# A change to a kernel

A Trainium2 kernel in Tile. Each change is traced through the code before it is run; then its result is given, and at the end why.

## The inputs

From the reference program:

~~~python
D_MODEL = 1024
BATCH = 1
SEQ = 512
DEPTH = 2
HEAD_DIM = 64
SWA_Q_HEADS = 8
SWA_KV_HEADS = 2
SWA_G = SWA_Q_HEADS // SWA_KV_HEADS
DSA_Q_HEADS = 8
DSA_KV_HEADS = 1
DSA_G = DSA_Q_HEADS // DSA_KV_HEADS
IDX_HEADS = 8
IDX_DIM = 32
TOPK_MAX = 256
WINDOW = 128
BLOCK = 128
ROPE_THETA = 10000.0
PLE_DIM = 256
MIX_WIDTH = (SWA_Q_HEADS + DSA_Q_HEADS) * HEAD_DIM
D_FF = -(-(8 * D_MODEL) // (3 * 256)) * 256
DN_ALPHA = (2 * DEPTH) ** 0.25
DN_BETA = (8 * DEPTH) ** -0.25
LN_EPS = 1e-5
NEG = -1e30
IN_SIZES = (SWA_Q_HEADS * HEAD_DIM, SWA_KV_HEADS * HEAD_DIM, SWA_KV_HEADS * HEAD_DIM,
            DSA_Q_HEADS * HEAD_DIM, DSA_KV_HEADS * HEAD_DIM, DSA_KV_HEADS * HEAD_DIM,
            IDX_HEADS * IDX_DIM, IDX_DIM, IDX_HEADS)
IN_COLS = sum(IN_SIZES)
kernel_name = "hymba_swa_sink_dsa_deepnorm_ple"
_drawn_inputs = setup_inputs
def setup_inputs(seed: int = 0) -> dict:
    key = jax.random.key(seed)
    ks = jax.random.split(key, 20)
    nrm = lambda k, shape, scale: jax.random.normal(k, shape, jnp.float32) * scale
    L = DEPTH
    offs = jax.random.randint(ks[2], (BATCH, 1), 0, 1024)
    positions = (offs + jnp.arange(SEQ)[None, :]).astype(jnp.int32)
    return {
        "x": nrm(ks[0], (BATCH, SEQ, D_MODEL), 1.0),
        "p": nrm(ks[1], (DEPTH, BATCH, SEQ, PLE_DIM), 1.0),
        "positions": positions,
        "ln_in_g": 1.0 + nrm(ks[3], (D_MODEL,), 0.02),
        "ln_in_b": nrm(ks[4], (D_MODEL,), 0.02),
        "w_in": nrm(ks[5], (L, D_MODEL, IN_COLS), D_MODEL ** -0.5),
        "attn_sinks": nrm(ks[6], (L, SWA_Q_HEADS), 0.5),
        "idx_k_g": 1.0 + nrm(ks[7], (L, IDX_DIM), 0.02),
        "idx_k_b": nrm(ks[8], (L, IDX_DIM), 0.02),
        "w_o": nrm(ks[9], (L, MIX_WIDTH, D_MODEL), DN_BETA * MIX_WIDTH ** -0.5),
        "ln1_g": 1.0 + nrm(ks[10], (L, D_MODEL), 0.02),
        "ln1_b": nrm(ks[11], (L, D_MODEL), 0.02),
        "w_gu": nrm(ks[12], (L, D_MODEL, 2 * D_FF), D_MODEL ** -0.5),
        "w_down": nrm(ks[13], (L, D_FF, D_MODEL), DN_BETA * D_FF ** -0.5),
        "w_pg": nrm(ks[14], (L, D_MODEL, D_MODEL), D_MODEL ** -0.5),
        "w_pp": nrm(ks[15], (L, PLE_DIM, D_MODEL), DN_BETA * PLE_DIM ** -0.5),
        "ln2_g": 1.0 + nrm(ks[16], (L, D_MODEL), 0.02),
        "ln2_b": nrm(ks[17], (L, D_MODEL), 0.02),
    }
def setup_inputs(seed=0):
    import zlib
    import numpy as np
    out = dict(_drawn_inputs(seed))
    spreads = {}
    factors = {'ln_in_g': 2.79, 'attn_sinks': 22.689, 'idx_k_g': 8.0, 'idx_k_b': 8.0, 'ln_in_b': 2.898}
    for name, (base, spread) in spreads.items():
        noise = np.random.default_rng([zlib.crc32(name.encode()), seed]).standard_normal(out[name].shape)
        drawn = base * np.exp(spread * noise) if base else spread * noise
        out[name] = __import__('jax').numpy.asarray(drawn.astype(out[name].dtype))
    for name, factor in factors.items():
        out[name] = (out[name] * factor).astype(out[name].dtype)
    return out
~~~

## The kernel

This version passes the check below.

~~~python
import math
from contextlib import ExitStack
import numpy as np
import concourse.bass as bass
import concourse.tile as tile
from concourse import mybir
from concourse._compat import with_exitstack
F32 = mybir.dt.float32
F32R = mybir.dt.float32r
I32 = mybir.dt.int32
AF = mybir.ActivationFunctionType
OP = mybir.AluOpType
L = 2
S = 512
D = 1024
NT = S // 128
KT = D // 128
HD = 64
NH = 8
IH = 8
ID = 32
TOPK = 128
FF = 2816
PD = 256
EPS = 1e-5
ALPHA = (2 * L) ** 0.25
NEG = -1e30
TAKEN = -3e38
THETA = 10000.0
QA, KA, QB, KB, QI, NIN = 0, 512, 768, 1280, 1408, 1704
NSLOT, NTMP = 28, 12
D_GI, D_K, D_Q, AHEAD = 8.0, 7.0, 7.0, 2
IDX_PACE, NSTART, R_MAIN, R_TOP = 1.2, 2, 0.6, 2e-3
QS = [("a", 0), ("a", 1), ("b", 0), ("b", 1)]
class Order:
    def __init__(self):
        self.now = 0.0
        self.held = []
    def later(self, delay, fn):
        self.held.append((self.now + delay, fn))
    def tick(self, cost):
        self.now += cost
        while self.held and self.held[0][0] <= self.now:
            self.held.pop(0)[1]()
    def flush(self):
        while self.held:
            self.held.pop(0)[1]()
    def run(self, *streams):
        live = [[0.0, n, g, r] for n, (g, r) in enumerate(streams)]
        while live:
            live.sort(key=lambda e: e[:2])
            for e in live:
                try:
                    c = next(e[2])
                except StopIteration:
                    live.remove(e)
                    break
                if c is not None:
                    c, pace = c if isinstance(c, tuple) else (c, c)
                    e[0] += pace / e[3]
                    self.tick(c)
                    break
            else:
                assert self.held, "every stream waits"
                self.held.pop(0)[1]()
@with_exitstack
def hybrid_kernel(ctx: ExitStack, tc: tile.TileContext, x, p, positions, ln_in_g, ln_in_b, w_in,
                  attn_sinks, idx_k_g, idx_k_b, w_o, ln1_g, ln1_b, w_gu, w_down, w_pg, w_pp,
                  ln2_g, ln2_b, inv_freq, out):
    nc = tc.nc
    PE, V, A, G, SP = nc.tensor, nc.vector, nc.scalar, nc.gpsimd, nc.sync
    const = ctx.enter_context(tc.tile_pool(name="const", bufs=1))
    wst = ctx.enter_context(tc.tile_pool(name="wst", bufs=3))
    wsp = ctx.enter_context(tc.tile_pool(name="wsp", bufs=5))
    slots = ctx.enter_context(tc.tile_pool(name="slots", bufs=NSLOT))
    tmp = ctx.enter_context(tc.tile_pool(name="tmp", bufs=NTMP))
    small = ctx.enter_context(tc.tile_pool(name="small", bufs=6))
    psum = ctx.enter_context(tc.tile_pool(name="psum", bufs=1, space=bass.MemoryType.PSUM))
    order = Order()
    def bank(tag, bufs, dt=F32):
        return psum.tile([128, 512], dt, name=tag, tag=tag, bufs=bufs)
    def acc():
        return bank("acc", 4)
    def slot(dt=F32R):
        return slots.tile([128, 512], dt, name="slot", tag="slot")
    def t2k(dt=F32):
        return tmp.tile([128, 512], dt, name="t2k", tag="t2k")
    def sm(n, name):
        return small.tile([128, n], F32, name=name, tag=name)
    def bcast_row(dst, src_ap, off, n):
        SP.dma_start(dst, bass.AP(tensor=src_ap.tensor, offset=src_ap.offset + off, ap=[[0, 128], [1, n]]))
    xt = []
    for t in range(NT):
        a = const.tile([128, D], F32, name=f"x{t}")
        SP.dma_start(a, x[0, t * 128:(t + 1) * 128, :])
        xt.append(a)
    gb = {}
    def load_gb(key, g_ap, b_ap, off):
        g_t = const.tile([128, D], F32, name="lng", tag="lng")
        b_t = const.tile([128, D], F32, name="lnb", tag="lnb")
        bcast_row(g_t, g_ap, off, D)
        bcast_row(b_t, b_ap, off, D)
        gb[key] = (g_t, b_t)
    load_gb("in", ln_in_g, ln_in_b, 0)
    wq = []
    def plan(a, *cols, extra=False):
        wq.append((a, cols, extra))
    def rows(w, k, a, c0, c1):
        return w[k * 128:(k + a) * 128, c0:c1]
    GROUPS = ((0, 6), (6, FF // 256))
    for l in range(L):
        for k in range(0, KT, 2):
            plan(2, rows(w_in[l], k, 2, QI, NIN))
        for k in range(0, KT, 2):
            plan(2, rows(w_in[l], k, 2, KA, KA + 256), rows(w_in[l], k, 2, KB, KB + 128))
        for c in (QA, QA + 256, QB, QB + 256):
            for k in range(0, KT, 4):
                plan(4, rows(w_in[l], k, 4, c, c + 256))
        for k0 in (0, 4):
            for h in range(2):
                for k in range(k0, k0 + 4, 2):
                    plan(2, rows(w_o[l], k, 2, h * 512, (h + 1) * 512))
        for lo, hi in GROUPS:
            for f in range(lo, hi):
                for c in (f * 256, FF + f * 256):
                    for k in range(0, KT, 4):
                        plan(4, rows(w_gu[l], k, 4, c, c + 256))
            for h in range(2):
                for f in range(lo, hi):
                    plan(2, rows(w_down[l], 2 * f, 2, h * 512, (h + 1) * 512))
        for h in range(2):
            for k in range(0, KT, 2):
                plan(2, rows(w_pg[l], k, 2, h * 512, (h + 1) * 512), extra=h == 1)
            plan(2, rows(w_pp[l], 0, 2, h * 512, (h + 1) * 512), extra=h == 1)
    wst_live, w_live = {}, {}
    W_AHEAD, ST_AHEAD = 5, 3
    wpos = dict(dma=0, split=0, use=0, room=W_AHEAD)
    def w_pump():
        while True:
            go = False
            if wpos["dma"] < len(wq) and wpos["dma"] < wpos["split"] + ST_AHEAD:
                a, cols, _ = wq[wpos["dma"]]
                n = sum(ap.shape[1] for ap in cols)
                st = wst.tile([128, 1024], F32, name="wst", tag="wst")
                sv = st[:, :a * n].rearrange("p (a n) -> p a n", a=a)
                o = 0
                for ap in cols:
                    SP.dma_start(sv[:, :, o:o + ap.shape[1]], ap.rearrange("(a p) n -> p a n", p=128))
                    o += ap.shape[1]
                wst_live[wpos["dma"]] = st
                wpos["dma"] += 1
                go = True
            if wpos["split"] < wpos["dma"] and (wpos["room"] or wq[wpos["split"]][2]):
                i = wpos["split"]
                a, cols, extra = wq[i]
                n = sum(ap.shape[1] for ap in cols)
                st = wst_live.pop(i)
                if extra:
                    w = [[slot() for _ in range(a)] for _ in range(2)]
                    for k in range(a):
                        A.copy(w[0][k], st[:, k * n:(k + 1) * n])
                        V.tensor_tensor(w[1][k], st[:, k * n:(k + 1) * n], w[0][k], OP.subtract)
                    w_live[i] = w
                else:
                    wpos["room"] -= 1
                    w = wsp.tile([128, 2, 1024], F32R, name="wsp", tag="wsp")
                    A.copy(w[:, 0, :a * n], st[:, :a * n])
                    G.tensor_tensor(w[:, 1, :a * n], st[:, :a * n], w[:, 0, :a * n], OP.subtract)
                    w = w[:, :, :a * n].rearrange("p s (a n) -> p s a n", a=a)
                    w_live[i] = [[w[:, r, k] for k in range(a)] for r in range(2)]
                wpos["split"] += 1
                go = True
            if not go:
                return
    def w_take():
        i = wpos["use"]
        wpos["use"] += 1
        assert i in w_live, (i, wpos)
        return w_live.pop(i)
    def w_rel():
        wpos["room"] += 1
        w_pump()
    w_pump()
    def mm3(o, sh, sl, mh, ml, start, stop):
        PE.matmul(o, sh, mh, start=start, stop=False)
        PE.matmul(o, sh, ml, start=False, stop=False)
        PE.matmul(o, sl, mh, start=False, stop=stop)
    jp = const.tile([128, 128], I32, name="jp")
    G.iota(jp, pattern=[[1, 128]], base=0, channel_multiplier=-1)
    idf = const.tile([128, 128], F32, name="idf")
    V.tensor_scalar(idf, jp, 0.0, None, op0=OP.is_equal)
    idr = const.tile([128, 128], F32R, name="idr")
    V.tensor_copy(idr, idf)
    causal = const.tile([128, S], F32, name="causal")
    G.memset(causal[:, :S - 128], 0.0)
    V.tensor_scalar(causal[:, S - 128:], jp, 0.0, NEG, op0=OP.is_gt, op1=OP.mult)
    win = const.tile([128, 256], F32, name="win")
    V.tensor_scalar(win[:, :128], jp, 0.0, NEG, op0=OP.is_le, op1=OP.mult)
    V.tensor_copy(win[:, 128:], causal[:, S - 128:])
    sink = const.tile([128, L, NH], F32, name="sink")
    bcast_row(sink.rearrange("p a b -> p (a b)"), attn_sinks, 0, L * NH)
    ikg = const.tile([128, L, ID], F32, name="ikg")
    ikb = const.tile([128, L, ID], F32, name="ikb")
    bcast_row(ikg.rearrange("p a b -> p (a b)"), idx_k_g, 0, L * ID)
    bcast_row(ikb.rearrange("p a b -> p (a b)"), idx_k_b, 0, L * ID)
    def rstd_of(var, n=1):
        v = sm(1, "lnv")
        s = sm(1, "lns")
        t = sm(1, "lnt")
        V.tensor_scalar(v, var, EPS, None, op0=OP.add)
        V.tensor_scalar(t.bitcast(I32), v.bitcast(I32), 1, None, op0=OP.logical_shift_right)
        V.tensor_scalar(s.bitcast(I32), t.bitcast(I32), -1.0, float(0x5F3759DF), op0=OP.mult, op1=OP.add)
        for _ in range(3):
            V.scalar_tensor_tensor(t, s, s, v, op0=OP.mult, op1=OP.mult)
            V.tensor_scalar(t, t, -0.5, 1.5, op0=OP.mult, op1=OP.add)
            V.tensor_tensor(s, s, t, OP.mult)
        return s
    stats = {}
    def ln_stats(t, h):
        if h == 0:
            stats[t] = small.tile([128, 2, 6], F32, name="bst", tag="bst")
        V.bn_stats(stats[t][:, h, :], xt[t][:, h * 512:(h + 1) * 512])
    def ln_apply(t, key):
        g_t, b_t = gb[key]
        mv = sm(2, "bmv")
        V.bn_aggr(mv, stats.pop(t))
        rs = rstd_of(mv[:, 1:2])
        nm = sm(1, "lnm")
        V.scalar_tensor_tensor(nm, mv[:, 0:1], -1.0, rs, op0=OP.mult, op1=OP.mult)
        c = slice(512, D)
        A.activation(xt[t][:, c], xt[t][:, c], AF.Identity, bias=nm, scale=rs)
        c = slice(0, 512)
        V.scalar_tensor_tensor(xt[t][:, c], xt[t][:, c], mv[:, 0:1], g_t[:, c], op0=OP.subtract, op1=OP.mult)
        V.scalar_tensor_tensor(xt[t][:, c], xt[t][:, c], rs, b_t[:, c], op0=OP.mult, op1=OP.add)
        c = slice(512, D)
        V.tensor_tensor(xt[t][:, c], xt[t][:, c], g_t[:, c], OP.mult)
        G.tensor_tensor(xt[t][:, c], xt[t][:, c], b_t[:, c], OP.add)
    fh = const.tile([128, KT, S], F32R, name="fh")
    fl = const.tile([128, KT, S], F32R, name="fl")
    def to_features(t):
        ts = slice(t * 128, (t + 1) * 128)
        for j in range(KT // 4):
            ps = bank("tp", 2)
            for i in range(4):
                k = 4 * j + i
                PE.transpose(ps[:, i * 128:(i + 1) * 128], xt[t][:, k * 128:(k + 1) * 128], idf)
            pv = ps.rearrange("p (a n) -> p a n", a=4)
            A.copy(fh[:, 4 * j:4 * j + 4, ts], pv)
            V.tensor_tensor(fl[:, 4 * j:4 * j + 4, ts], pv, fh[:, 4 * j:4 * j + 4, ts], OP.subtract)
    for t in range(NT):
        for h in range(2):
            ln_stats(t, h)
        ln_apply(t, "in")
    posi = const.tile([128, NT], I32, name="posi")
    SP.dma_start(posi, bass.AP(tensor=positions.tensor, offset=positions.offset, ap=[[1, 128], [128, NT]]))
    invf = const.tile([128, 48], F32, name="invf")
    bcast_row(invf, inv_freq, 0, 48)
    posf = const.tile([128, NT], F32, name="posf")
    V.tensor_copy(posf, posi)
    cos64 = const.tile([128, NT, 64], F32, name="cos64")
    sin64 = const.tile([128, NT, 64], F32, name="sin64")
    cos32 = const.tile([128, NT, 32], F32, name="cos32")
    sin32 = const.tile([128, NT, 32], F32, name="sin32")
    def split_bits(v, bits):
        e = math.floor(math.log2(abs(v)))
        q = 2.0 ** (e - bits + 1)
        return math.floor(v / q) * q
    def rotary():
        n = NT * 48
        ang, kk, aa = t2k(), t2k(), t2k()
        a3 = ang[:, :n].rearrange("p (t f) -> p t f", t=NT)
        V.tensor_tensor(a3, posf[:, :, None].to_broadcast([128, NT, 48]),
                        invf[:, None, :].to_broadcast([128, NT, 48]), OP.mult)
        magic = 1.5 * 2.0 ** 23
        for period, bits, terms in ((2 * math.pi * 4096, 7, 6), (2 * math.pi, 11, 4)):
            V.tensor_scalar(kk[:, :n], ang[:, :n], 1.0 / period, magic, op0=OP.mult, op1=OP.add)
            V.tensor_scalar(kk[:, :n], kk[:, :n], magic, None, op0=OP.subtract)
            rest = period
            for i in range(terms):
                c = split_bits(rest, bits) if i < terms - 1 else float(np.float32(rest))
                rest -= c
                V.scalar_tensor_tensor(ang[:, :n], kk[:, :n], -c, ang[:, :n], op0=OP.mult, op1=OP.add)
        lim = 3.1415925
        V.tensor_scalar(ang[:, :n], ang[:, :n], lim, -lim, op0=OP.min, op1=OP.max)
        V.tensor_scalar(kk[:, :n], ang[:, :n], -1.0, None, op0=OP.mult)
        V.tensor_tensor(kk[:, :n], kk[:, :n], ang[:, :n], OP.max)
        V.tensor_scalar(kk[:, :n], kk[:, :n], -1.0, math.pi / 2, op0=OP.mult, op1=OP.add)
        A.activation(aa[:, :n], ang[:, :n], AF.Sin)
        A.activation(kk[:, :n], kk[:, :n], AF.Sin)
        s3 = aa[:, :n].rearrange("p (t f) -> p t f", t=NT)
        c3 = kk[:, :n].rearrange("p (t f) -> p t f", t=NT)
        for c_t, s_t, f0, h in ((cos64, sin64, 0, 32), (cos32, sin32, 32, 16)):
            V.tensor_copy(c_t[:, :, :h], c3[:, :, f0:f0 + h])
            V.tensor_copy(c_t[:, :, h:], c3[:, :, f0:f0 + h])
            V.tensor_copy(s_t[:, :, h:], s3[:, :, f0:f0 + h])
            V.tensor_scalar(s_t[:, :, :h], s3[:, :, f0:f0 + h], -1.0, None, op0=OP.mult)
    rotary()
    def rope(src, t, n, d, hi, lo, dup):
        h = d // 2
        c_t, s_t = (cos64, sin64) if d == 64 else (cos32, sin32)
        t1 = t2k()[:, :n * d].rearrange("p (n d) -> p n d", n=n)
        t2 = t2k()[:, :n * d].rearrange("p (n d) -> p n d", n=n)
        V.tensor_tensor(t1, src, c_t[:, t, None, :].to_broadcast([128, n, d]), OP.mult)
        V.tensor_tensor(t2[:, :, :h], src[:, :, h:], s_t[:, t, None, :h].to_broadcast([128, n, h]), OP.mult)
        V.tensor_tensor(t2[:, :, h:], src[:, :, :h], s_t[:, t, None, h:].to_broadcast([128, n, h]), OP.mult)
        G.tensor_tensor(t1, t1, t2, OP.add)
        s = t1 if dup == 1 else t1[:, :, None, :].to_broadcast([128, n, dup, d])
        A.copy(hi, s)
        G.tensor_tensor(lo, s, hi, OP.subtract)
    def turn(dst, src, n):
        ps = bank("tp", 2, F32R)
        for i in range(n):
            PE.transpose(ps[:, i * 128:(i + 1) * 128], src[:, i * 128:(i + 1) * 128], idr)
        A.copy(dst, ps[:, :n * 128])
    ALL = ((0, 1), (2, 3))
    TAIL = ((0, 1), (2,), (3,))
    def tok(t):
        return slice(t * 128, (t + 1) * 128)
    def from_f(t, k):
        return fh[:, k, tok(t)], fl[:, k, tok(t)]
    def take(n):
        return [w_take() for _ in range(n)]
    def project(ws, n, blocks, lhs, done, last, nk=KT):
        a = nk // len(ws)
        ps = [acc() for _ in blocks]
        for k in range(nk):
            wh, wl = (ws[k // a][r][k % a] for r in range(2))
            for i, t in enumerate(blocks):
                xh, xl = lhs(t, k)
                mm3(ps[i][:, :n], xh, xl, wh, wl, k == 0, k == nk - 1)
            if last and k % a == a - 1:
                w_rel()
            yield 3 * len(blocks) * 0.218 * n / 512
        for i, t in enumerate(blocks):
            done(t, ps[i])
    for l in range(L):
        kT = {(c, s): slot() for c in range(3) for s in range(2)}
        kiT = slot()
        qiT, qT, work, wi, vt, ma = {}, {}, {}, {}, {}, {}
        ready = set()
        def gi_out(t, ps):
            st, mv = sm(6, "kst6"), sm(2, "kmv")
            V.bn_stats(st, ps[:, 256:288])
            V.bn_aggr(mv, st)
            rs = rstd_of(mv[:, 1:2])
            kn = sm(ID, "kn")
            V.scalar_tensor_tensor(kn, ps[:, 256:288], mv[:, 0:1], ikg[:, l], op0=OP.subtract, op1=OP.mult)
            V.scalar_tensor_tensor(kn, kn, rs, ikb[:, l], op0=OP.mult, op1=OP.add)
            ks = slot()
            iv = ks[:, :128].rearrange("p (s u d) -> p s u d", s=2, u=2)
            rope(kn[:, None, :], t, 1, ID, iv[:, None, 0], iv[:, None, 1], 2)
            qs = []
            if t > 0:
                wi[t] = small.tile([128, IH], F32, name="wi", tag="wi", bufs=4)
                V.tensor_scalar(wi[t], ps[:, 288:296], IH ** -0.5 * ID ** -0.5, None, op0=OP.mult)
                qs = [slot(), slot()]
                r1 = ps[:, :256].rearrange("p (n d) -> p n d", n=IH)
                for j in range(2):
                    qv = qs[j].rearrange("p (n u s d) -> p n u s d", n=4, u=2, s=2)
                    rope(r1[:, 4 * j:4 * j + 4], t, 4, ID, qv[:, :, :, 0], qv[:, :, :, 1], 2)
            def turns():
                turn(kiT[:, tok(t)], ks, 1)
                for j, q in enumerate(qs):
                    qiT[t, j] = slot()
                    turn(qiT[t, j], q, 4)
                ready.add(("i", t))
                order.tick(0.6)
            order.later(D_GI, turns)
        def kv_out(t, ps):
            vt[t] = slot(F32)
            G.memset(vt[t][:, :448], 0.0)
            kss = []
            for c0, n, o in ((0, 2, 0), (2, 1, 256)):
                ks = slot()
                kv = ks[:, :n * 256].rearrange("p (n s u d) -> p n s u d", n=n, s=2, u=2)
                rope(ps[:, o:o + n * 64].rearrange("p (n d) -> p n d", n=n), t, n, HD, kv[:, :, 0], kv[:, :, 1], 2)
                for i in range(n):
                    v = o + (n + i) * 64
                    A.copy(vt[t][:, 64 + 128 * (c0 + i):128 * (c0 + i + 1)], ps[:, v:v + 64])
                kss.append((c0, n, ks))
            def turns():
                for c0, n, ks in kss:
                    pt = bank("tp", 2, F32R)
                    for i in range(2 * n):
                        PE.transpose(pt[:, i * 128:(i + 1) * 128], ks[:, i * 128:(i + 1) * 128], idr)
                    for i in range(2 * n):
                        A.copy(kT[c0 + i // 2, i % 2][:, tok(t)], pt[:, i * 128:(i + 1) * 128])
                ready.add(("k", t))
                order.tick(0.4)
            order.later(D_K, turns)
        def q_out(kind, g):
            def f(t, ps):
                qs = slot()
                qv = qs.rearrange("p (n s d) -> p n s d", n=4, s=2)
                rope(ps[:, :256].rearrange("p (n d) -> p n d", n=4), t, 4, HD, qv[:, :, 0], qv[:, :, 1], 1)
                def turns():
                    qo = slot()
                    turn(qo, qs, 4)
                    qT[kind, t, g] = qo
                    ready.add((kind, t, g))
                    order.tick(0.3)
                order.later(D_Q, turns)
            return f
        def wait(*keys):
            while not all(k in ready for k in keys):
                yield None
        def index():
            for t in range(1, NT):
                yield from wait(*[("i", b) for b in range(t + 1)])
                nk = (t + 1) * 128
                work[t] = const.tile([128, nk], F32, name=f"work{t}", tag=f"work{t}")
                for h in range(IH):
                    ps = bank("sc", 2)
                    PE.matmul(ps[:, :nk], qiT[t, h // 4][:, (h % 4) * 128:(h % 4 + 1) * 128], kiT[:, :nk],
                              start=True, stop=True)
                    r = t2k()
                    A.activation(r[:, :nk], ps[:, :nk], AF.Relu)
                    V.scalar_tensor_tensor(work[t], r[:, :nk], wi[t][:, h:h + 1],
                                           causal[:, S - nk:] if h == 0 else work[t], op0=OP.mult, op1=OP.add)
                    yield 0.22 * nk / 512, IDX_PACE
                ready.add(("w", t))
        def topk():
            for t in range(1, NT):
                yield from wait(("w", t))
                w = work[t]
                for _ in range(TOPK // 8):
                    m8 = sm(8, "m8")
                    V.max(m8, w)
                    V.match_replace(w, m8, w, TAKEN)
                    yield 1e-3
                V.tensor_scalar(w, w, TAKEN / 2, NEG, op0=OP.is_gt, op1=OP.mult)
                ready.add(("s", t))
        def scores(kind, t, g, st):
            if kind == "a":
                k0, nk, c = max(0, t - 1) * 128, (256 if t else 128), g
                mask = win if t else win[:, 128:]
                yield from wait((kind, t, g), *[("k", b) for b in range(max(2, t + 1))])
            else:
                k0, nk, c = 0, (t + 1) * 128, 2
                yield from wait((kind, t, g), *[("k", b) for b in range(max(2, t + 1))], *[("s", t)] * (t > 0))
                mask = work[t] if t else causal[:, S - 128:]
            nn = max(nk, 256)
            per = 512 // nn
            mx, ng, sums = sm(4, "mx"), sm(4, "ng"), sm(4, "sums")
            es = []
            for j in range(4):
                if j % per == 0:
                    ps, e = bank("sc", 2), t2k()
                o = j % per * nn
                for s in range(2):
                    PE.matmul(ps[:, o:o + nn], qT[kind, t, g][:, j * 128:(j + 1) * 128], kT[c, s][:, k0:k0 + nn],
                              start=(s == 0), stop=(s == 1))
                es.append(e[:, o:o + nk])
                V.tensor_tensor_reduce(es[j], ps[:, o:o + nk], mask, HD ** -0.5, -3e38, op0=OP.add, op1=OP.max,
                                       accum_out=mx[:, j:j + 1])
                yield 0.44 * nn / 512
            if kind == "a":
                sk = sink[:, l, 4 * g:4 * g + 4]
                V.tensor_tensor(mx, mx, sk, OP.max)
            V.tensor_scalar(ng, mx, -1.0, None, op0=OP.mult)
            for j in range(4):
                A.activation(es[j], es[j], AF.Exp, bias=ng[:, j:j + 1], scale=1.0, accum_out=sums[:, j:j + 1])
            if kind == "a":
                ek = sm(4, "ek")
                V.tensor_tensor(ek, sk, ng, OP.add)
                A.activation(ek, ek, AF.Exp)
                V.tensor_tensor(sums, sums, ek, OP.add)
            V.reciprocal(sums, sums)
            rb = small.tile([128, 256], F32, name="rb", tag="rb", bufs=3)
            V.tensor_copy(rb.rearrange("p (j d) -> p j d", j=4), sums[:, :, None].to_broadcast([128, 4, 64]))
            st.extend([es, rb, k0 // 128, nk // 128])
        def values(kind, t, g, st):
            es, rb, b0, nb = st
            c = g if kind == "a" else 2
            o = acc()[:, :256].rearrange("p (a n) -> p a n", a=2)
            pts = {}
            if kind == "b":
                yield from wait("x read")
            def pv(b):
                for u in range(2):
                    f = 64 + 128 * c - 64 * u
                    PE.matmul(o, vt[b0 + b][:, f:f + 128], pts[b][:, u], start=b == 0 and u == 0,
                              stop=b == nb - 1 and u == 1)
            for b in range(nb):
                ps = bank("tp", 2)
                for j in range(4):
                    PE.transpose(ps[:, j * 128:(j + 1) * 128], es[j][:, b * 128:(b + 1) * 128], idf)
                pt = t2k()
                A.copy(pt, ps)
                pts[b] = pt.rearrange("p (a u n) -> p u a n", a=2, u=2)
                yield 0.44
                if b:
                    pv(b - 1)
                    yield 0.87
            pr = bank("tp", 2)
            for a in range(2):
                PE.transpose(pr[:, a * 128:(a + 1) * 128], rb[:, a * 128:(a + 1) * 128], idf)
            tt = t2k()
            rr, of = (tt[:, i * 256:(i + 1) * 256].rearrange("p (a n) -> p a n", a=2) for i in range(2))
            A.copy(rr, pr[:, :256].rearrange("p (a n) -> p a n", a=2))
            yield 0.44
            pv(nb - 1)
            yield 0.87
            V.tensor_tensor(of, o, rr, OP.mult)
            if kind == "a":
                m = ma[t, g] = slot().rearrange("p (s a n) -> p s a n", s=2, a=2)
                hi, lo = m[:, 0], m[:, 1]
            else:
                k = 4 + 2 * g
                hi, lo = fh[:, k:k + 2, tok(t)], fl[:, k:k + 2, tok(t)]
            A.copy(hi, of)
            G.tensor_tensor(lo, of, hi, OP.subtract)
            ready.add(("m" + kind, t, g))
        units = [("a", t, g) for g in range(2) for t in range(NT)] + [("b", t, g) for t in range(NT) for g in range(2)]
        def attention():
            st = {}
            for i in range(len(units) + AHEAD):
                gs = []
                if i < len(units):
                    st[i] = []
                    gs.append(scores(*units[i], st[i]))
                if i >= AHEAD:
                    gs.append(values(*units[i - AHEAD], st.pop(i - AHEAD)))
                while gs:
                    none = True
                    for g in list(gs):
                        try:
                            c = next(g)
                        except StopIteration:
                            gs.remove(g)
                            none = False
                            continue
                        if c is not None:
                            none = False
                            yield c
                    if none:
                        yield None
        def res_out(h, scale, norm=None, stat=False):
            c = slice(h * 512, (h + 1) * 512)
            def f(t, ps):
                if scale is None:
                    V.tensor_tensor(xt[t][:, c], ps, xt[t][:, c], OP.add)
                else:
                    V.scalar_tensor_tensor(xt[t][:, c], xt[t][:, c], scale, ps, op0=OP.mult, op1=OP.add)
                if stat:
                    ln_stats(t, h)
                if norm is not None:
                    ln_apply(t, norm)
            return f
        def from_ma(t, k):
            m = ma[t, k // 2]
            return m[:, 0, k % 2], m[:, 1, k % 2]
        def queries(kind, g):
            ws = take(2)
            for b in ALL:
                yield from project(ws, 256, b, from_f, q_out(kind, g), b is ALL[-1])
        def start():
            ws = take(4)
            for t in range(NT):
                if l == 0 or t == 3:
                    to_features(t)
                    yield 0.9
                yield from project(ws, 296, (t,), from_f, gi_out, t == 3)
            ws = take(4)
            for b in ALL:
                yield from project(ws, 384, b, from_f, kv_out, b is ALL[-1])
            for q in QS[:NSTART]:
                yield from queries(*q)
        def rest():
            for q in QS[NSTART:]:
                yield from queries(*q)
            ready.add("x read")
            yield from wait(*[("ma", t, g) for t in range(NT) for g in range(2)])
            for h in range(2):
                ws = take(2)
                for b in ALL:
                    yield from project(ws, 512, b, from_ma, res_out(h, ALPHA), b is ALL[-1], 4)
        order.run((start(), 1.0), (index(), 1.0))
        order.run((rest(), R_MAIN), (attention(), 1.0), (topk(), R_TOP))
        order.flush()
        load_gb(("1", l), ln1_g, ln1_b, l * D)
        wo = [take(2), take(2)]
        def last_o():
            for b in TAIL:
                for h in range(2):
                    yield from project(wo[h], 512, b, lambda t, k: from_f(t, k + 4),
                                       res_out(h, None, ("1", l) if h == 1 else None, True), b is TAIL[-1], 4)
        order.run((last_o(), 1.0))
        load_gb(("2", l), ln2_g, ln2_b, l * D)
        def gate_up(first):
            ps = {}
            ws = take(4)
            if first:
                to_features(0)
                to_features(1)
            for r in ((0, 256), (256, 512)) if first else ((0, 512),):
                for j in range(2):
                    for f in range(2):
                        if (j, f) not in ps:
                            ps[j, f] = acc()
                    for k in range(KT):
                        wh, wl = (ws[2 * j + k // 4][s][k % 4] for s in range(2))
                        for f in range(2):
                            fs = slice(f * 128, (f + 1) * 128)
                            mm3(ps[j, f][:, r[0]:r[1]], wh[:, fs], wl[:, fs],
                                fh[:, k, r[0]:r[1]], fl[:, k, r[0]:r[1]], k == 0, k == KT - 1)
                        if r[1] == 512 and k % 4 == 3:
                            w_rel()
                    if first and r[0] == 0:
                        to_features(2 + j)
            hs = []
            for f in range(2):
                a, b = t2k(), t2k()
                A.activation(a, ps[0, f], AF.Silu)
                V.tensor_tensor(b, ps[1, f], a, OP.mult)
                h = [slot(), slot()]
                A.copy(h[0], b)
                V.tensor_tensor(h[1], b, h[0], OP.subtract)
                hs.append(h)
            return hs
        for gi, (lo, hi) in enumerate(GROUPS):
            hs = []
            for f in range(lo, hi):
                hs += gate_up(f == 0)
                if gi == 1 and f == lo:
                    pT = {}
                    for k in range(2):
                        ps = bank("tp", 2)
                        for t in range(NT):
                            o = t % 2 * 256 + k * 128
                            PE.transpose(ps[:, tok(t)], pin[t // 2][:, o:o + 128], idf)
                        pT[k] = [slot(), slot()]
                        A.copy(pT[k][0], ps)
                        V.tensor_tensor(pT[k][1], ps, pT[k][0], OP.subtract)
            if gi == 0:
                pin = [slot(F32), slot(F32)]
                for i in range(2):
                    SP.dma_start(pin[i].rearrange("p (t n) -> p t n", t=2),
                                 p[l, 0, i * 256:(i + 1) * 256].rearrange("(t p) n -> p t n", p=128))
            for h in range(2):
                ps = [acc() for _ in range(NT)]
                n = len(hs)
                for j in range(n):
                    if j % 2 == 0:
                        w = w_take()
                    for t in range(NT):
                        mm3(ps[t], hs[j][0][:, tok(t)], hs[j][1][:, tok(t)], w[0][j % 2], w[1][j % 2],
                            j == 0, j == n - 1)
                    if j % 2 == 1:
                        w_rel()
                for t in range(NT):
                    res_out(h, ALPHA if gi == 0 else None)(t, ps[t])
        wg = [take(5) if h == 0 else None for h in range(2)]
        for b in TAIL:
            for h in range(2):
                if wg[h] is None:
                    wg[h] = take(5)
                ws = wg[h]
                c = slice(h * 512, (h + 1) * 512)
                ps = [acc() for _ in b]
                pq = [bank("sc", 2) for _ in b]
                for k in range(KT):
                    w = ws[k // 2]
                    for i, t in enumerate(b):
                        mm3(ps[i], *from_f(t, k), w[0][k % 2], w[1][k % 2], k == 0, k == KT - 1)
                    if b is TAIL[-1] and h == 0 and k % 2 == 1:
                        w_rel()
                for k in range(2):
                    w = ws[4]
                    for i, t in enumerate(b):
                        mm3(pq[i], pT[k][0][:, tok(t)], pT[k][1][:, tok(t)], w[0][k], w[1][k], k == 0, k == 1)
                if b is TAIL[-1] and h == 0:
                    w_rel()
                for i, t in enumerate(b):
                    a = t2k()
                    A.activation(a, ps[i], AF.Sigmoid)
                    V.tensor_tensor(a, pq[i], a, OP.mult)
                    V.tensor_tensor(xt[t][:, c], xt[t][:, c], a, OP.add)
                    ln_stats(t, h)
                    if h == 1:
                        ln_apply(t, ("2", l))
                        if l == L - 1:
                            SP.dma_start(out[0, tok(t), :], xt[t])
            if l < L - 1 and b == (2,):
                to_features(0)
                to_features(1)
        if l < L - 1:
            to_features(2)
_INS = ["x", "p", "positions", "ln_in_g", "ln_in_b", "w_in", "attn_sinks", "idx_k_g", "idx_k_b", "w_o",
        "ln1_g", "ln1_b", "w_gu", "w_down", "w_pg", "w_pp", "ln2_g", "ln2_b"]
def kernel(**inputs):
    import concourse.bacc as _bacc
    from concourse.bass_utils import run_bass_kernel_spmd as _run
    nc = _bacc.Bacc("TRN2", target_bir_lowering=False, num_devices=1)
    arrays, args = {}, []
    ins = [(n, np.ascontiguousarray(np.asarray(inputs[n]))) for n in _INS]
    inv = np.concatenate([THETA ** -(np.arange(h, dtype=np.float32) / np.float32(h)).astype(np.float64)
                          for h in (HD // 2, ID // 2)]).astype(np.float32)
    for name, a in ins + [("inv_freq", inv)]:
        arrays[f"in_{name}_dram"] = a
        args.append(nc.dram_tensor(f"in_{name}_dram", a.shape, mybir.dt.from_np(a.dtype), kind="ExternalInput").ap())
    o = nc.dram_tensor("out_0_dram", (1, S, D), F32, kind="ExternalOutput").ap()
    with tile.TileContext(nc) as tc:
        hybrid_kernel(tc, *args, o)
    r = _run(nc, [arrays], core_ids=[0])
    return r.results[0]["out_0_dram"]
~~~

## The check

Each version is built for the chip and then run in the instruction-level simulator with its race detector on. The run must end, and the outputs must be finite and agree with the reference within bounds. A version can fail by a data race, a semaphore race, a deadlock, NaN or inf, wrong values, a read of memory that it has not written, or a refusal by the build. The simulator fills memory that was never written with NaN and refuses most reads of bytes that still belong to an earlier tile. Tile gives a tile its slot at its first write; tiles of one tag take their slots in the order in which the code first writes them, while other ready work may be reordered; a deadlock over slots is found when the kernel is built. The race detector takes semaphore waits and drains, with what follows from them, as order. Queue order serves between TensorE's matmuls and transposes, except in the row-tile case below; on another engine it does not order a compute instruction's write after an earlier compute instruction's read, whatever the distance. It also counts as data races, when nothing orders them, two engines on one PSUM bank and 32-partition quadrant, reads included; two matmuls from different row tiles of one tiling mode into one bank and quadrant; and two Pool instructions in which different Q7 cores both read or both write the same 16 partitions, the cores being counted from each operand's start partition. A wait on an engine's compute instruction covers its earlier compute instructions. Most reads of SBUF or PSUM bytes last written under another tensor's name are refused, padding included.

## Change 1, to the kernel above

~~~diff
--- before.py
+++ after.py
@@ -30,7 +30,7 @@
 QA, KA, QB, KB, QI, NIN = 0, 512, 768, 1280, 1408, 1704
 NSLOT, NTMP = 28, 12
 D_GI, D_K, D_Q, AHEAD = 8.0, 7.0, 7.0, 2
-IDX_PACE, NSTART, R_MAIN, R_TOP = 1.2, 2, 0.6, 2e-3
+IDX_PACE, NSTART, R_MAIN, R_TOP = 1.2, 2, 0.6, 1e-3
 QS = [("a", 0), ("a", 1), ("b", 0), ("b", 1)]
 class Order:
     def __init__(self):
@@ -74,11 +74,11 @@
     wsp = ctx.enter_context(tc.tile_pool(name="wsp", bufs=5))
     slots = ctx.enter_context(tc.tile_pool(name="slots", bufs=NSLOT))
     tmp = ctx.enter_context(tc.tile_pool(name="tmp", bufs=NTMP))
-    small = ctx.enter_context(tc.tile_pool(name="small", bufs=6))
+    small = ctx.enter_context(tc.tile_pool(name="small", bufs=4))
     psum = ctx.enter_context(tc.tile_pool(name="psum", bufs=1, space=bass.MemoryType.PSUM))
     order = Order()
     def bank(tag, bufs, dt=F32):
-        return psum.tile([128, 512], dt, name=tag, tag=tag, bufs=bufs)
+        return psum.tile([128, 512], dt, name="bank", tag="bank", bufs=8)
     def acc():
         return bank("acc", 4)
     def slot(dt=F32R):
@@ -91,9 +91,14 @@
         SP.dma_start(dst, bass.AP(tensor=src_ap.tensor, offset=src_ap.offset + off, ap=[[0, 128], [1, n]]))
     xt = []
     for t in range(NT):
-        a = const.tile([128, D], F32, name=f"x{t}")
-        SP.dma_start(a, x[0, t * 128:(t + 1) * 128, :])
-        xt.append(a)
+        xt.append(const.tile([128, D], F32, name=f"x{t}"))
+    def load_x(t):
+        SP.dma_start(xt[t], x[0, t * 128:(t + 1) * 128, :])
+    load_x(0)
+    posi = const.tile([128, NT], I32, name="posi")
+    SP.dma_start(posi, bass.AP(tensor=positions.tensor, offset=positions.offset, ap=[[1, 128], [128, NT]]))
+    invf = const.tile([128, 48], F32, name="invf")
+    bcast_row(invf, inv_freq, 0, 48)
     gb = {}
     def load_gb(key, g_ap, b_ap, off):
         g_t = const.tile([128, D], F32, name="lng", tag="lng")
@@ -102,6 +107,7 @@
         bcast_row(b_t, b_ap, off, D)
         gb[key] = (g_t, b_t)
     load_gb("in", ln_in_g, ln_in_b, 0)
+    load_x(1)
     wq = []
     def plan(a, *cols, extra=False):
         wq.append((a, cols, extra))
@@ -181,6 +187,8 @@
         wpos["room"] += 1
         w_pump()
     w_pump()
+    load_x(2)
+    load_x(3)
     def mm3(o, sh, sl, mh, ml, start, stop):
         PE.matmul(o, sh, mh, start=start, stop=False)
         PE.matmul(o, sh, ml, start=False, stop=False)
@@ -204,14 +212,18 @@
     bcast_row(ikg.rearrange("p a b -> p (a b)"), idx_k_g, 0, L * ID)
     bcast_row(ikb.rearrange("p a b -> p (a b)"), idx_k_b, 0, L * ID)
     def rstd_of(var, n=1):
-        v = sm(1, "lnv")
-        s = sm(1, "lns")
-        t = sm(1, "lnt")
+        v = sm(n, f"lnv{n}")
+        s = sm(n, f"lns{n}")
+        t = sm(n, f"lnt{n}")
         V.tensor_scalar(v, var, EPS, None, op0=OP.add)
         V.tensor_scalar(t.bitcast(I32), v.bitcast(I32), 1, None, op0=OP.logical_shift_right)
         V.tensor_scalar(s.bitcast(I32), t.bitcast(I32), -1.0, float(0x5F3759DF), op0=OP.mult, op1=OP.add)
         for _ in range(3):
-            V.scalar_tensor_tensor(t, s, s, v, op0=OP.mult, op1=OP.mult)
+            if n == 1:
+                V.scalar_tensor_tensor(t, s, s, v, op0=OP.mult, op1=OP.mult)
+            else:
+                V.tensor_tensor(t, s, s, OP.mult)
+                V.tensor_tensor(t, t, v, OP.mult)
             V.tensor_scalar(t, t, -0.5, 1.5, op0=OP.mult, op1=OP.add)
             V.tensor_tensor(s, s, t, OP.mult)
         return s
@@ -220,7 +232,7 @@
         if h == 0:
             stats[t] = small.tile([128, 2, 6], F32, name="bst", tag="bst")
         V.bn_stats(stats[t][:, h, :], xt[t][:, h * 512:(h + 1) * 512])
-    def ln_apply(t, key):
+    def ln_apply(t, key, last=False):
         g_t, b_t = gb[key]
         mv = sm(2, "bmv")
         V.bn_aggr(mv, stats.pop(t))
@@ -232,9 +244,13 @@
         c = slice(0, 512)
         V.scalar_tensor_tensor(xt[t][:, c], xt[t][:, c], mv[:, 0:1], g_t[:, c], op0=OP.subtract, op1=OP.mult)
         V.scalar_tensor_tensor(xt[t][:, c], xt[t][:, c], rs, b_t[:, c], op0=OP.mult, op1=OP.add)
+        if last:
+            SP.dma_start(out[0, t * 128:(t + 1) * 128, c], xt[t][:, c])
         c = slice(512, D)
         V.tensor_tensor(xt[t][:, c], xt[t][:, c], g_t[:, c], OP.mult)
-        G.tensor_tensor(xt[t][:, c], xt[t][:, c], b_t[:, c], OP.add)
+        (V if last else G).tensor_tensor(xt[t][:, c], xt[t][:, c], b_t[:, c], OP.add)
+        if last:
+            SP.dma_start(out[0, t * 128:(t + 1) * 128, c], xt[t][:, c])
     fh = const.tile([128, KT, S], F32R, name="fh")
     fl = const.tile([128, KT, S], F32R, name="fl")
     def to_features(t):
@@ -247,14 +263,12 @@
             pv = ps.rearrange("p (a n) -> p a n", a=4)
             A.copy(fh[:, 4 * j:4 * j + 4, ts], pv)
             V.tensor_tensor(fl[:, 4 * j:4 * j + 4, ts], pv, fh[:, 4 * j:4 * j + 4, ts], OP.subtract)
-    for t in range(NT):
+    def ln_in(t):
         for h in range(2):
             ln_stats(t, h)
         ln_apply(t, "in")
-    posi = const.tile([128, NT], I32, name="posi")
-    SP.dma_start(posi, bass.AP(tensor=positions.tensor, offset=positions.offset, ap=[[1, 128], [128, NT]]))
-    invf = const.tile([128, 48], F32, name="invf")
-    bcast_row(invf, inv_freq, 0, 48)
+    ln_in(0)
+    ln_in(1)
     posf = const.tile([128, NT], F32, name="posf")
     V.tensor_copy(posf, posi)
     cos64 = const.tile([128, NT, 64], F32, name="cos64")
@@ -295,15 +309,21 @@
             V.tensor_copy(s_t[:, :, h:], s3[:, :, f0:f0 + h])
             V.tensor_scalar(s_t[:, :, :h], s3[:, :, f0:f0 + h], -1.0, None, op0=OP.mult)
     rotary()
-    def rope(src, t, n, d, hi, lo, dup):
+    ln_in(2)
+    ln_in(3)
+    def rope(src, t, n, d, hi, lo, dup, each=False):
         h = d // 2
         c_t, s_t = (cos64, sin64) if d == 64 else (cos32, sin32)
+        if each:
+            c_t, s_t = c_t[:, t:t + n], s_t[:, t:t + n]
+        else:
+            c_t, s_t = (q[:, t, None, :].to_broadcast([128, n, d]) for q in (c_t, s_t))
         t1 = t2k()[:, :n * d].rearrange("p (n d) -> p n d", n=n)
         t2 = t2k()[:, :n * d].rearrange("p (n d) -> p n d", n=n)
-        V.tensor_tensor(t1, src, c_t[:, t, None, :].to_broadcast([128, n, d]), OP.mult)
-        V.tensor_tensor(t2[:, :, :h], src[:, :, h:], s_t[:, t, None, :h].to_broadcast([128, n, h]), OP.mult)
-        V.tensor_tensor(t2[:, :, h:], src[:, :, :h], s_t[:, t, None, h:].to_broadcast([128, n, h]), OP.mult)
-        G.tensor_tensor(t1, t1, t2, OP.add)
+        V.tensor_tensor(t1, src, c_t, OP.mult)
+        V.tensor_tensor(t2[:, :, :h], src[:, :, h:], s_t[:, :, :h], OP.mult)
+        V.tensor_tensor(t2[:, :, h:], src[:, :, :h], s_t[:, :, h:], OP.mult)
+        V.tensor_tensor(t1, t1, t2, OP.add)
         s = t1 if dup == 1 else t1[:, :, None, :].to_broadcast([128, n, dup, d])
         A.copy(hi, s)
         G.tensor_tensor(lo, s, hi, OP.subtract)
@@ -338,17 +358,16 @@
         kiT = slot()
         qiT, qT, work, wi, vt, ma = {}, {}, {}, {}, {}, {}
         ready = set()
+        kin, kmv = {}, {}
         def gi_out(t, ps):
-            st, mv = sm(6, "kst6"), sm(2, "kmv")
+            u = t % 2
+            if u == 0:
+                kin[t] = sm(2 * ID, "kin").rearrange("p (u d) -> p u d", u=2)
+                kmv[t] = sm(4, "kmv").rearrange("p (u d) -> p u d", u=2)
+            st = sm(6, "kst6")
+            A.copy(kin[t - u][:, u], ps[:, 256:288])
             V.bn_stats(st, ps[:, 256:288])
-            V.bn_aggr(mv, st)
-            rs = rstd_of(mv[:, 1:2])
-            kn = sm(ID, "kn")
-            V.scalar_tensor_tensor(kn, ps[:, 256:288], mv[:, 0:1], ikg[:, l], op0=OP.subtract, op1=OP.mult)
-            V.scalar_tensor_tensor(kn, kn, rs, ikb[:, l], op0=OP.mult, op1=OP.add)
-            ks = slot()
-            iv = ks[:, :128].rearrange("p (s u d) -> p s u d", s=2, u=2)
-            rope(kn[:, None, :], t, 1, ID, iv[:, None, 0], iv[:, None, 1], 2)
+            V.bn_aggr(kmv[t - u][:, u], st)
             qs = []
             if t > 0:
                 wi[t] = small.tile([128, IH], F32, name="wi", tag="wi", bufs=4)
@@ -358,8 +377,19 @@
                 for j in range(2):
                     qv = qs[j].rearrange("p (n u s d) -> p n u s d", n=4, u=2, s=2)
                     rope(r1[:, 4 * j:4 * j + 4], t, 4, ID, qv[:, :, :, 0], qv[:, :, :, 1], 2)
+            if u == 1:
+                t0 = t - 1
+                kn, mv = kin[t0], kmv[t0]
+                rs = rstd_of(mv[:, :, 1], 2)
+                for i in range(2):
+                    V.scalar_tensor_tensor(kn[:, i], kn[:, i], mv[:, i, 0:1], ikg[:, l], op0=OP.subtract, op1=OP.mult)
+                    V.scalar_tensor_tensor(kn[:, i], kn[:, i], rs[:, i:i + 1], ikb[:, l], op0=OP.mult, op1=OP.add)
+                ks = slot()
+                iv = ks[:, :256].rearrange("p (t s u d) -> p t s u d", t=2, s=2, u=2)
+                rope(kn, t0, 2, ID, iv[:, :, 0], iv[:, :, 1], 2, each=True)
             def turns():
-                turn(kiT[:, tok(t)], ks, 1)
+                if u == 1:
+                    turn(kiT[:, t0 * 128:(t + 1) * 128], ks, 2)
                 for j, q in enumerate(qs):
                     qiT[t, j] = slot()
                     turn(qiT[t, j], q, 4)
@@ -678,9 +708,7 @@
                     V.tensor_tensor(xt[t][:, c], xt[t][:, c], a, OP.add)
                     ln_stats(t, h)
                     if h == 1:
-                        ln_apply(t, ("2", l))
-                        if l == L - 1:
-                            SP.dma_start(out[0, tok(t), :], xt[t])
+                        ln_apply(t, ("2", l), l == L - 1)
             if l < L - 1 and b == (2,):
                 to_features(0)
                 to_features(1)
~~~

### Trace

1. The diff in order.
   - R_TOP goes from 2e-3 to 1e-3, which changes stream interleaving only.
   - The `small` pool default goes from 6 to 4 bufs.
   - PSUM tags acc, tp and sc become one tag "bank" with 8 bufs.
   - The x tiles are allocated first and loaded by `load_x`; the posi and invf loads move up.
   - `rstd_of` takes width n, with tags lnv1/lnv2 and so on.
   - `ln_apply(last)` stores each half of xt and moves the final add to V.
   - `ln_in` is interleaved with `rotary`.
   - `rope` gains `each`, and its add moves from G to V.
   - `gi_out` pairs blocks: kin [128,2,32], kmv [128,2,2], one ks per pair, and a `turn` of two blocks only when u == 1.
   - The whole-row output DMA is removed.

2. PSUM: could one tag deadlock? In emission order, `project` holds at most 2 accumulators beside attention, `values` holds 1, each `scores` tile is read right after its matmuls, and tp tiles are copied at once. `gate_up` holds 4 plus a transient tp. The tail holds 2 ps and 2 pq. The down projection holds 4. None exceeds 8. Slots come from a free pool, so a long-lived accumulator does not block a rotation. F32 and F32R tiles have equal size, one 2 KiB bank each. The count closes this.

3. PSUM bits: in `scores` with nn = 256, two groups share a bank, and the second `start` clears bits over the whole bank. The first group is already stopped and takes no further matmul. The Trainium skill's PSUM page says only the bits are cleared, not the data, so nothing is lost.

4. Small pool at 4: bst has two live in `TAIL` block (0,1). mx, ng and sums belong to one `scores` at a time, since `attention` runs each `scores` to its end before the next unit. kin and kmv live across two `gi_out` calls, one pair at a time. wi keeps bufs=4 for three tiles. Enough.

5. Loads: do x2 and x3 behind `w_pump` on SP stall? The initial pump emits DMAs 0..7 and splits 0..4. The later DMAs need wst slots freed by A.copy and G.tensor_tensor, which read only wst data. None needs x. posi and invf are written before `posf` and `rotary` read them. The x names are explicit as before. No cycle.

6. `rstd_of(mv[:, :, 1], 2)`: var is [128,2] with step 2, v is [128,2], and t and s are written whole before they are read. The n = 2 branch computes t = s*s and then t*v, which equals the old product. `rs[:, i:i+1]` is a [128,1] scalar in SBUF. Legal.

7. `rope(kn, t0, 2, ID, ..., each=True)`: c_t[:, t0:t0+2] is [128,2,32], kn is [128,2,32], and iv[:, :, 0] is [128,2,2,32], matching the dup broadcast. ks[:, :256] is filled by hi and lo (s = 0, 1), so both 128-column blocks are written. `turn(..., ks, 2)` reads exactly those. kin half 0 is written at even t by A.copy and half 1 at odd t, both before use. Shapes hold.

8. When is kiT written? In `turns`: `if u == 1: turn(kiT[:, t0 * 128:(t + 1) * 128], ks, 2)`. So t=0 writes nothing, t=1 writes columns 0:256, t=2 writes nothing, and t=3 writes 256:512. Yet `ready.add(("i", t))` runs for every t. The reader in `index` waits on `("i", b) for b in range(t + 1)` and then reads `kiT[:, :nk]`, nk = (t+1)*128. For t=1, it waits on i0 and i1 and reads 0:256: written. For t=2, it waits only through i2 and reads 0:384, whose columns 256:384 come from turns(3). Does the emission order happen to place turns(3) first?

9. Order clock for l=0. A GI step costs 3*0.218*296/512 = 0.378, eight per block = 3.03, plus 0.9 per `to_features`.
   - Block 0 ends at 3.93, so turns(0) is due at 11.93.
   - Block 1 ends at 7.85, so turns(1) is due at 15.85.
   - Block 2 ends at 11.78, so turns(2) is due at 19.78.
   - The yield at 12.68 fires turns(0), and its tick(0.6) gives 13.28.
   - After seven steps of block 3 the clock is 15.92. turns(1) fires, giving 16.52.
   - `index` still has stream clock 0, so it runs all 8 heads of t=1: cost 8*0.11 = 0.88, clock 17.40, stream clock 9.6. Then it waits on i2.
   - The last step of block 3 gives 17.78; `gi_out(3)` runs and turns(3) is due at 25.78.

10. The KV projection costs 0.981 per step: 18.76, 19.74, 20.72. The last passes 19.78, so turns(2) fires, adding ("i", 2) without touching kiT. The clock is 21.32. The `index` stream clock 9.6 is below that of `start`, about 18.6, so `index` is tried first. It allocates work[2] and emits `PE.matmul(ps[:, :nk], qiT[2, 0]..., kiT[:, :384])`. turns(3) is 4.5 units away, and the eight heads of t=2 add only 8*0.165 = 1.32. All eight matmuls are emitted before any writer of columns 256:384.

11. Could the dependency tracker repair this? It orders accesses from traced history. A read traced before the write gets no wait on it; the later write is instead held behind the read. So the bytes are unwritten under this tile on every schedule.

12. What lies in those bytes? kiT is first written in turns(1). Slot tiles written earlier are qs for t=1 (two), ks for the pair, and qs for t=2 (two). If its slot is new, the columns are never-written NaN memory; if reused, they belong to an earlier tile. Either way it is a read of memory this tile never wrote.

13. Remaining places. The `last` half stores follow the final V write of each half, which Tile tracks. V.tensor_tensor on SBUF operands is legal. Moving rope's add to V keeps its sources. R_TOP slows the topk stream's virtual clock, so it gets more turns; its work is still gated by `wait(("w", t))`.

14. Weighing: the only fault found is the early ("i", 2) signal. It is fixed by emission order in layer 0, hence certain. The forecast is a refused or NaN-fed read of kiT columns 256:384 by the t=2 index matmul, an uninitialised read first.

Verdict before the run: it reads memory that it has not written, or goes out of bounds (chance of passing: 3 in 100).

### Result

The version read memory that it had not written, or went out of bounds.

~~~text
RuntimeError: Attempt to read data for sbuf tensor slot_299 (id: 75) accessed memory that's partially uninitialized
~~~

## Trying a fix

Steps 8 to 12 found it. `slot_299`, in sbuf, is likely kiT: "partially uninitialized" fits columns 0:256 written and 256:384 not. The wait must cover the whole pair; changing it in `index` leaves the paired turn and each block's own signal alone.

~~~diff
--- before.py
+++ after.py
@@ -437,5 +437,5 @@
         def index():
             for t in range(1, NT):
-                yield from wait(*[("i", b) for b in range(t + 1)])
+                yield from wait(*[("i", b) for b in range((t | 1) + 1)])
                 nk = (t + 1) * 128
                 work[t] = const.tile([128, nk], F32, name=f"work{t}", tag=f"work{t}")
~~~

For t=1 the wait still names blocks 0 and 1; for t=2 it now names 0 to 3, so the turn into 256:512 is emitted before the 384-column read. Block 3's signal comes without `index`, so no stream cycle arises. The t=2 query tiles live longer, but the count stays far below 28 slots, and `index` ends before the query projections. A hidden fault in the shared PSUM tag or the count of 12 t2k tiles remains the main risk. Chance of passing: 88 in 100.

The patched version passed the check.

The run confirms that the longer wait in `index` removes the unwritten read; the patched version was not run on a chip. The patch cures the fault: at t=2 the matmuls need the keys that block 3's callback writes. It gives up starting t=2 before that callback, and the wait also covers block 3's query turns. Another place to mend is `turns`, by a separate key raised after the paired write.

## Why change 1 failed

The rule for a matmul like this one, that it must be emitted after the write of all the bytes it reads, comes from the code and the message. In the kernel before the change, `turn(kiT[:, tok(t)], ks, 1)` preceded every `("i", t)`, which protected the reader. A chip (not run) would be harmed: query block 2 would score its own key block from stale bytes, and top-k would select by them.

The trace in hindsight. The forecast was right. Step 8 found the early signal, and steps 9 and 10 showed that the emission order exposes it.

Step 9 slips in rounding: "eight per block = 3.03" is 3.02, so block 0 ends at 3.92 (due 11.92), block 2 at 11.77 (due 19.77), the next yield is at 12.67, and turns(0) brings it to 13.27. The order is unchanged.

Step 5 is loose in "which read only wst data": `G.tensor_tensor` also reads `w[:, 0, :a * n]`, a wsp tile that `A.copy` filled. It still needs no x, so the conclusion stands.

Step 13 is false in "R_TOP slows the topk stream's virtual clock" and in "so it gets more turns": `e[0] += pace / e[3]` with pace 1e-3 advances the topk clock by 1.0 per step instead of 0.5, so it gets fewer turns.

Step 12 left open whether the slot was fresh or reused; the message says that part was uninitialized. The patched version keeps the single PSUM tag, the four small buffers and the moved loads, and it passed with them in the simulator; no run tested them alone.

To carry over. When a producer is batched over pairs of blocks but a ready key is still raised per block, check for each key that the columns its reader takes were already written, and run the emission clock for the even block of the later pair.
